# A change to a kernel

A Trainium2 kernel in Tile. Each change is traced through the code before it is run; then its result is given, and at the end why.

## The inputs

From the reference program:

~~~python
D_MODEL = 1024
BATCH = 1
SEQ = 256
DEPTH = 1
DEC_BATCH = 1
DEC_SEQ = 256
PAST_LEN = 128
GRID_W = 64
NA_HEADS = 16
NA_HEAD_DIM = 64
NA_WIDTH = NA_HEADS * NA_HEAD_DIM
WIN_R = 8
WIN_C = 16
QCB = WIN_C
KCB = 2 * WIN_C
NCB = GRID_W // QCB
SSD_EXPAND = 2
D_INNER = SSD_EXPAND * D_MODEL
SSD_HEAD_DIM = 64
SSD_HEADS = D_INNER // SSD_HEAD_DIM
SSD_GROUPS = 8
SSD_STATE = 128
SSD_CONV = 5
SSD_CHUNK = 128
CONV_CH = D_INNER + 2 * SSD_GROUPS * SSD_STATE
MEM_TOKENS = 256
MEM_HEADS = 4
MEM_HEAD_DIM = 256
MEM_WIDTH = MEM_HEADS * MEM_HEAD_DIM
N_BRANCH = 3
D_FF = 2816
IN_SIZES = (NA_WIDTH, NA_WIDTH, NA_WIDTH, MEM_WIDTH, D_INNER, CONV_CH, 2 * SSD_HEADS, N_BRANCH * D_MODEL)
IN_WIDTH = 3 * NA_WIDTH + MEM_WIDTH + D_INNER + CONV_CH + 2 * SSD_HEADS + N_BRANCH * D_MODEL
RMS_EPS = 1e-6
NEG_INF = -1e30
kernel_name = 'hybrid_na_ssd_memory_encoder'
_first_inputs = setup_inputs
_narrow_inputs = setup_inputs
~~~

The reference program's inputs, by name, type and shape:

~~~text
x_prompt: float32 [1, 256, 1024]
x_sample: float32 [1, 256, 1024]
mem_prompt: float32 [1, 256, 1024]
mem_sample: float32 [1, 256, 1024]
ffn1_norm: float32 [1, 1024]
ffn1_w_gate: float32 [1, 1024, 2816]
ffn1_w_up: float32 [1, 1024, 2816]
ffn1_w_down: float32 [1, 2816, 1024]
mix_norm: float32 [1, 1024]
w_in: float32 [1, 1024, 13376]
na_q_norm: float32 [1, 64]
na_k_norm: float32 [1, 64]
na_rpb: float32 [1, 16, 15, 31]
conv_w: float32 [1, 5, 4096]
conv_b: float32 [1, 4096]
dt_bias_f: float32 [1, 32]
dt_bias_b: float32 [1, 32]
a_log_f: float32 [1, 32]
a_log_b: float32 [1, 32]
ssd_d: float32 [1, 32]
ssd_norm: float32 [1, 2048]
mem_norm: float32 [1, 1024]
w_mem_kv: float32 [1, 1024, 2048]
mem_q_norm: float32 [1, 256]
mem_k_norm: float32 [1, 256]
w_br_na: float32 [1, 1024, 1024]
w_br_ssd: float32 [1, 2048, 1024]
w_br_mem: float32 [1, 1024, 1024]
w_out: float32 [1, 1024, 1024]
ffn2_norm: float32 [1, 1024]
ffn2_w_gate: float32 [1, 1024, 2816]
ffn2_w_up: float32 [1, 1024, 2816]
ffn2_w_down: float32 [1, 2816, 1024]
~~~

## The kernel

This version passes the check below. Parts that the changes do not touch are left out, as marked.

~~~python
from collections import deque
import numpy as np
import concourse.bass as bass
from concourse import mybir
F32 = mybir.dt.float32
F32R = mybir.dt.float32r
I32 = mybir.dt.int32
AF = mybir.ActivationFunctionType
ALU = mybir.AluOpType
AX = mybir.AxisListType
PSUM = bass.MemoryType.PSUM
D = 1024
NT = 512
KD = 8
DFF = 2816
HALF = 11
EPS = 1e-6
MAGIC = float(0x5F3759DF)
NEG = -1e30
KEY0 = (0, 8, 24, 32)
STRIP0 = (16, 8, 8, 0)
COL_V, COL_QM, COL_Z, COL_X, COL_B, COL_C, COL_DT, COL_G = (
    2048, 3072, 4096, 6144, 8192, 9216, 10240, 10304)
def make_plan():
    s = []
    def a(kind, key, mat, col, ks=((0, 8),), m=128):
        s.append((kind, key, [(mat, k0, nk, col, m) for k0, nk in ks]))
    def quad(kind, q, mat, col):
        for c in range(4):
            s.append((kind, (q, c), [(mat, 2 * c, 2, col, 512)]))
# ... lines 31 to 38 left out
    def gate(br, j):
        a("gate", (br, j), "w_in", COL_G + 1024 * ("na", "ssd", "mem").index(br) + 128 * j)
    def branch(br, j):
        a("br", (br, j), "w_br_" + br, 128 * j, ks=((0, 8), (8, 8)) if br == "ssd" else ((0, 8),))
# ... lines 43 to 45 left out
    quad("vm", 0, "w_mem_kv", 1024)
    quad("vm", 1, "w_mem_kv", 1536)
    quad("qm", 0, "w_in", COL_QM)
    quad("qm", 1, "w_in", COL_QM + 512)
    quad("v", 0, "w_in", COL_V)
    quad("v", 1, "w_in", COL_V + 512)
    for hf in range(2):
        quad("q", hf, "w_in", 512 * hf)
        quad("k", hf, "w_in", 1024 + 512 * hf)
    for j in range(8):
# ... lines 56 to 68 stand in the diff
        gate("ssd", j)
    for j in range(8):
        branch("ssd", j)
    for m in range(8):
        a("wo", m, "w_out", m * 128)
    ffn("ffn2")
    return s
PLAN = make_plan()
CHUNKS = [c for _, _, cs in PLAN for c in cs]
OFFS = np.concatenate([[0], np.cumsum([128 * nk * m for _, _, nk, _, m in CHUNKS])])
WTOTAL = int(OFFS[-1])
PCOLS = {}
_n = 0
for _name, _w in (("ffn1", 8), ("mix", 8), ("mem", 8), ("ffn2", 8), ("cw", 160), ("cb", 32), ("qn", 1), ("kn", 1),
                  ("mqn", 2), ("mkn", 2), ("sn", 16), ("dd", 16), ("dtb", 1), ("al", 1)):
# ... lines 84 to 90 stand in the diff
        nc = self.nc
        self.T, self.V, self.S, self.G = nc.tensor, nc.vector, nc.scalar, nc.gpsimd
        pool = lambda name, bufs, **kw: ctx.enter_context(tc.tile_pool(name=name, bufs=bufs, **kw))
        self.pc = pool("pc", 1)
        self.pg = pool("pg", 67)
        self.pb = pool("pb", 6)
        self.pw = pool("pw", 3)
        self.ps_ = pool("psm", 12)
        self.pm = pool("pm", 5, space=PSUM)
        self.pd = pool("pd", 3, space=PSUM)
        self.dr = pool("dr", 1, space=bass.MemoryType.DRAM)
        self.uid = 0
# ... lines 103 to 109 stand in the diff
        self.uid += 1
        return f"{p}{self.uid}"
    def g(self, dt=F32, p="g", shape=(128, 512)):
        return self.pg.tile(list(shape), dt, tag="g", name=self.name(p))
    def big(self, p="b"):
        return self.pb.tile([128, 1024], F32, tag="b", name=self.name(p))
    def small(self, n, p="s"):
        return self.ps_.tile([128, n], F32, tag="s%d" % (8 if n <= 8 else 32), name=self.name(p))
    def bank(self, p="m"):
        return self.pm.tile([128, 512], F32, tag="m", name=self.name(p))
    def sbank(self, p="d"):
        return self.pd.tile([128, 512], F32, tag="d", name=self.name(p))
# ... lines 122 to 136 stand in the diff
        self.tt(lo, x, hi.bitcast(F32), ALU.subtract)
    def split_tile(self, x, p):
        hi, lo = self.g(F32R, p + "h"), self.g(F32R, p + "l")
        self.S.copy(hi, x)
        self.sub_hi(lo, x, hi)
        return hi, lo
    def split_gain(self, x, gain, p):
        hi, lo = self.g(F32R, p + "h"), self.g(F32R, p + "l")
        self.act(hi, x, AF.Copy, scale=gain)
        self.stt(lo, x, gain, hi.bitcast(F32), ALU.mult, ALU.subtract)
# ... lines 147 to 158 stand in the diff
            i = self.n_dma
            _, _, nk, _, m = CHUNKS[i]
            if m == 64 or m == 128 or m == 512:
                n = nk * m
            t = self.pw.tile([128, 1024], F32, tag="raw", name=self.name("wr"))
            src = self.a["w"][int(OFFS[i]):int(OFFS[i + 1])].rearrange("(p n) -> p n", p=128)
            self.nc.sync.dma_start(out=t[:, :n], in_=src)
            self.raw[i] = t
            self.n_dma += 1
            if self.n_dma - self.n_split > 2:
                break
        while self.n_split < min(ci + 3, len(CHUNKS)):
            i = self.n_split
            _, _, nk, _, m = CHUNKS[i]
            n = nk * m
            if i not in self.raw:
                self.ahead(ci)
                continue
            t = self.raw.pop(i)
            hi = self.pw.tile([128, 1024], F32R, tag="hi", name=self.name("wh"))
            lo = self.pw.tile([128, 1024], F32R, tag="lo", name=self.name("wl"))
            self.S.copy(hi[:, :n], t[:, :n])
            self.tt(lo[:, :n], t[:, :n], hi[:, :n].bitcast(F32), ALU.subtract)
            v = lambda z: z[:, :n].rearrange("p (k m) -> p k m", k=nk)
            self.split[i] = (v(hi), v(lo))
# ... lines 184 to 207 stand in the diff
            f()
    def run(self):
        self.setup()
        ci = 0
        for kind, key, chunks in PLAN:
            pre = getattr(self, "pre_" + kind, None)
            if pre:
                pre(key)
            evac = getattr(self, "do_" + kind)(key, list(range(ci, ci + len(chunks))))
            ci += len(chunks)
            if not self.hold:
# ... lines 219 to 225 stand in the diff
        self.consts = self.pc.tile([128, NCONST], F32, name="consts")
        self.params = self.pc.tile([128, NPAR], F32, name="params")
        S = self.S
        S.dma_start(out=self.params, in_=self.a["params"])
        self.x = []
        for k in range(KD):
            t = self.g(p="x")
            S.dma_start(out=t, in_=self.a["xT"][:, k, :])
# ... lines 234 to 243 stand in the diff
        self.scr_x = self.dr.tile([KD, 128, NT], F32, name="scr_x")
        self.scr_v = self.dr.tile([NT, D], F32, name="scr_v")
        self.scr_r = self.dr.tile([2, 32, 2, 256], F32, name="scr_r")
        self.scr_o = self.dr.tile([16, 128, NT], F32, name="scr_o")
        self.ahead(-1)
        self.xs_start("ffn1")
        for k in range(KD):
            self.x_tile(k)
        c0 = PCOLS["sn"]
        self.ts(self.half, self.params[:, c0:c0 + 32], 0.5, ALU.mult)
    def xs_start(self, which):
        self.xg, self.acc, self.gname = [], None, which
    def sq_tile(self, x):
        q = self.g(p="sq")
        self.act(q, x, AF.Square)
        if self.acc is None:
            self.acc = q
        else:
            self.tt(self.acc, self.acc, q, ALU.add)
    def x_tile(self, k):
        self.xg.append(self.split_gain(self.x[k], self.par(self.gname, k), "xg"))
        self.sq_tile(self.x[k])
# ... lines 266 to 282 stand in the diff
            self.T.matmul(ps[:, s], self.ones, dg[:, s], start=True, stop=True)
        return ps
    def t_R(self, acc):
        ps = self.rows_to_cols(acc)
        dg = self.spread(self.rsqrt(ps[:, 0:4], 4, 1.0 / D))
        yield
        ps = self.spread_mm(dg)
        self.R = self.g(p="R")
        self.V.tensor_copy(self.R, ps)
        self.hold = False
    def unit(self, cis, xs, m=128):
        ps = self.bank()
        n = sum(CHUNKS[c][2] for c in cis)
        i = 0
        for c in cis:
            self.ahead(c)
            wh, wl = self.split.pop(c)
            for kk in range(CHUNKS[c][2]):
                xh, xl = xs[i]
                self.T.matmul(ps[:m], wh[:, kk, :], xh, start=i == 0, stop=False)
                self.T.matmul(ps[:m], wh[:, kk, :], xl, start=False, stop=False)
                self.T.matmul(ps[:m], wl[:, kk, :], xh, start=False, stop=i == n - 1)
                i += 1
        return ps
    def quad(self, key, cis, xs):
        _, c = key
        if c == 0:
            self.qb = [self.bank("q") for _ in range(4)]
        ci, = cis
        self.ahead(ci)
        wh, wl = self.split.pop(ci)
        order = [(kk, t) for kk in range(2) for t in range(4)] if c < 3 else [(kk, t) for t in range(4) for kk in range(2)]
        for kk, t in order:
            k = 2 * c + kk
            xh, xl = (z[:, t * 128:(t + 1) * 128] for z in xs[k])
            self.T.matmul(self.qb[t], xh, wh[:, kk, :], start=k == 0, stop=False)
            self.T.matmul(self.qb[t], xl, wh[:, kk, :], start=False, stop=False)
            self.T.matmul(self.qb[t], xh, wl[:, kk, :], start=False, stop=k == KD - 1)
        return self.qb if c == 3 else None
    def do_g(self, key, cis):
# ... lines 323 to 325 left out
        ps = self.unit(cis, self.xg)
        def evac():
            t = self.g(p="gp")
            self.tt(t, ps, self.R, ALU.mult)
            s = self.g(p="sl")
            self.act(s, t, AF.Silu)
            self.tt(s, s, self.R, ALU.mult)
            self.sR = s
        return evac
    def do_u(self, key, cis):
        f, j = key
        ps = self.unit(cis, self.xg)
        def evac():
            t = self.g(p="h")
            self.tt(t, ps, self.sR, ALU.mult)
            self.h.append(self.split_tile(t, "h"))
        return evac
    def pre_d(self, key):
        f, hf, m = key
# ... lines 345 to 351 stand in the diff
        f, hf, m = key
        ps = self.unit(cis, self.h)
        def evac():
            x = self.x[m]
            self.stt(x, ps, 0.5, x, ALU.mult, ALU.add)
            if hf == 1:
                if f == "ffn1":
                    self.sq_tile(x)
                    if m == 7:
                        self.later("u", self.t_u(self.acc))
                else:
                    self.G.dma_start(out=self.a["out"][m], in_=x)
        return evac
    def t_mem(self):
# ... lines 366 to 372 stand in the diff
        for k in range(KD):
            self.mg.append(self.split_gain(raw[k], self.par("mem", k), "mg"))
            q = self.g(p="mq")
            self.act(q, raw[k], AF.Square)
            if acc is None:
                acc = q
            else:
                self.tt(acc, acc, q, ALU.add)
# ... lines 381 to 386 stand in the diff
        yield from self.t_R(acc)
        yield
        self.u = []
        for k in range(KD):
            t = self.g(p="ut")
            self.stt(t, self.x[k], self.par("mix", k), self.R, ALU.mult, ALU.mult)
            self.u.append(self.split_tile(t, "u"))
            self.G.dma_start(out=self.scr_x[k], in_=self.x[k])
            if k % 2:
                yield
# ... lines 397 to 399 left out
    def do_km(self, key, cis):
        qb = self.quad(key, cis, self.mg)
        if qb is None:
            return None
        q = key[0]
        def evac():
            raw = []
            for t in range(4):
                r = self.g(p="kr")
                self.act(r, qb[t], AF.Copy, scale=self.rm[:, t:t + 1])
                raw.append(r)
            self.later(("km", q), self.t_qkm(raw, "mkn", self.o.setdefault("km", {}), q))
        return evac
    def do_vm(self, key, cis):
        qb = self.quad(key, cis, self.mg)
        if qb is None:
            return None
        def evac():
            for t in range(4):
                r = self.g(p="vm")
                self.act(r, qb[t], AF.Copy, scale=self.rm[:, t:t + 1])
# ... lines 421 to 424 left out
    def do_qm(self, key, cis):
        qb = self.quad(key, cis, self.u)
        if qb is None:
            return None
        q = key[0]
        def evac():
            raw = []
            for t in range(4):
                r = self.g(p="qr")
                self.S.copy(r, qb[t])
                raw.append(r)
            self.later(("qm", q), self.t_qkm(raw, "mqn", self.o.setdefault("qm", {}), q))
            for h in (2 * q, 2 * q + 1):
                for b in range(2):
                    self.later(("am", h, b), self.t_am(h, b), (("qm", q), ("km", q)))
        return evac
    def t_qkm(self, raw, gain, dst, q):
        ss = self.small(8, "ss")
        for t in range(4):
            for h in range(2):
# ... lines 445 to 450 stand in the diff
                self.ts(v, v, r[:, 2 * t + h:2 * t + h + 1], ALU.mult)
        yield
        for ct in range(4):
            ps = self.sbank("tr")
            for t in range(4):
                s = slice(t * 128, (t + 1) * 128)
                self.T.transpose(ps[:, s], raw[t][:, ct * 128:(ct + 1) * 128], self.ident)
            o = self.g(p="qkT")
            self.ts(o, ps, self.par(gain, ct % 2), ALU.mult)
            dst[4 * q + ct] = o
            if ct % 2:
                yield
    def t_am(self, h, b):
        qT, kT = self.o["qm"], self.o["km"]
        bs = slice(b * 256, (b + 1) * 256)
        ps = self.sbank("am")
        for qt in range(2):
            for ct in range(2):
                self.T.matmul(ps[:, qt * 256:(qt + 1) * 256],
                              qT[2 * h + ct][:, b * 256 + qt * 128:b * 256 + (qt + 1) * 128],
                              kT[2 * h + ct][:, bs], start=ct == 0, stop=ct == 1)
        mx, nm, sm, rc = (self.small(2, "mx") for _ in range(4))
        self.V.tensor_reduce(out=mx, in_=ps.rearrange("p (q k) -> p q k", q=2), op=ALU.max, axis=AX.X)
        self.ts(nm, mx, -1.0 / 16, ALU.mult)
        p = self.g(p="pm")
        for qt in range(2):
            self.act(p[:, qt * 256:(qt + 1) * 256], ps[:, qt * 256:(qt + 1) * 256], AF.Exp,
                     scale=1.0 / 16, bias=nm[:, qt:qt + 1], accum_out=sm[:, qt:qt + 1])
        self.V.reciprocal(rc, sm)
        for qt in range(2):
            v = p[:, qt * 256:(qt + 1) * 256]
            self.ts(v, v, rc[:, qt:qt + 1], ALU.mult)
        yield
        ps = self.sbank("amT")
        for kt in range(2):
            for qt in range(2):
                self.T.transpose(ps[:, kt * 256 + qt * 128:kt * 256 + (qt + 1) * 128],
                                 p[:, qt * 256 + kt * 128:qt * 256 + (kt + 1) * 128], self.ident)
        pT = self.g(p="pmT")
        self.S.copy(pT, ps)
        yield
        ps = self.sbank("amo")
        for ct in range(2):
            c0 = (h % 2) * 256 + ct * 128
            for kt in range(2):
                self.T.matmul(ps[:, ct * 256:(ct + 1) * 256], self.o[("vm", h // 2, 2 * b + kt)][:, c0:c0 + 128],
                              pT[:, kt * 256:(kt + 1) * 256], start=kt == 0, stop=kt == 1)
        for ct in range(2):
            k = ("om", 2 * h + ct)
            if k not in self.o:
                self.o[k] = (self.g(F32R, "omh"), self.g(F32R, "oml"))
            hi, lo = self.o[k]
            v = ps[:, ct * 256:(ct + 1) * 256]
            self.S.copy(hi[:, bs], v)
            self.sub_hi(lo[:, bs], v, hi[:, bs])
    def do_v(self, key, cis):
        qb = self.quad(key, cis, self.u)
        if qb is None:
            return None
        q = key[0]
        def evac():
# ... lines 512 to 518 stand in the diff
        if qb is None:
            return None
        q = key[0]
        def evac():
            raw = []
            for t in range(4):
                r = self.g(p=which + "r")
                self.S.copy(r, qb[t])
                raw.append(r)
            self.o[(which, q)] = raw
            self.later((which, q), self.t_qkn(raw))
            if which == "k":
                for pr in range(4 * q, 4 * q + 4):
                    self.later(("na", pr), self.t_na(pr), (("q", q), ("k", q)))
        return evac
    def do_k(self, key, cis):
        return self.do_q(key, cis, "k")
    def t_qkn(self, raw):
        ss = self.small(32, "ns")
        for t in range(4):
            j = self.g(p="jn")
            self.act(j, raw[t], AF.Square)
# ... lines 541 to 546 stand in the diff
    def t_na(self, pr):
        V, S, T = self.V, self.S, self.T
        hf, lp = divmod(pr, 4)
        vt = self.big("nv").rearrange("p (b n c) -> p b n c", b=2, n=4)
        sv = self.scr_v
# ... lines 552 to 560 stand in the diff
        ps = self.sbank("qT")
        for t in range(4):
            T.transpose(ps[:, t * 128:(t + 1) * 128], self.o[("q", hf)][t][:, cs], self.ident)
        qv = qbd.rearrange("p (b n h r c) -> p b n h r c", b=2, n=4, h=2, r=4)
        pv = ps.rearrange("p (b r n c) -> p b n r c", b=2, r=4, n=4)
        for h in range(2):
            rows = slice(64 * h, 64 * h + 64)
            for b in range(2):
                for n in range(0, 4, 4):
                    self.ts(qv[rows, b, :, h, :, :], pv[rows, b], self.par("qn", 0, rows), ALU.mult)
        yield
        ps = self.sbank("kT")
        for t in range(4):
            T.transpose(ps[:, t * 128:(t + 1) * 128], self.o[("k", hf)][t][:, cs], self.ident)
        kT = self.g(p="kT")
        self.act(kT, ps, AF.Copy, scale=self.par("kn"))
        bias = self.g(p="bi")
        bv = bias.rearrange("p (n r k) -> p n r k", n=4, r=4)
        sv4 = st[:, :192].rearrange("p (r k) -> p r k", r=4)
        for n in range(4):
            self.tt(bv[:, n], sv4[:, :, STRIP0[n]:STRIP0[n] + 32],
                    self.namask[:, n:n + 1, :].to_broadcast([128, 4, 32]), ALU.add)
        yield
        hi, lo = self.g(F32R, "onh"), self.g(F32R, "onl")
        self.o[("on", pr)] = (hi, lo)
        q4 = qbd.rearrange("p (b n q) -> p b n q", b=2, n=4)
        for b in range(2):
            ps = self.sbank("ns")
            kv = kT[:, b * 256:(b + 1) * 256].rearrange("p (r k) -> p r k", r=4)
            for n in range(4):
                T.matmul(ps[:, n * 128:(n + 1) * 128].rearrange("p (r k) -> p r k", r=4), q4[:, b, n, :],
                         kv[:, :, KEY0[n]:KEY0[n] + 32], start=True, stop=True)
            t_ = self.g(p="nt")
            self.stt(t_, ps, 0.125, bias, ALU.mult, ALU.add)
            mx, sm, rc = (self.small(4, "nm") for _ in range(3))
            V.tensor_reduce(out=mx, in_=t_.rearrange("p (n k) -> p n k", n=4), op=ALU.max, axis=AX.X, negate=True)
            for n in range(4):
                v = t_[:, n * 128:(n + 1) * 128]
                self.act(v, v, AF.Exp, bias=mx[:, n:n + 1], accum_out=sm[:, n:n + 1])
            V.reciprocal(rc, sm)
            for n in range(4):
                v = t_[:, n * 128:(n + 1) * 128]
                self.ts(v, v, rc[:, n:n + 1], ALU.mult)
            yield
            ps = self.sbank("nT")
            for n in range(4):
                T.transpose(ps[:, n * 128:(n + 1) * 128], t_[:, n * 128:(n + 1) * 128], self.ident)
            pT = self.g(p="npT")
            S.copy(pT, ps)
            yield
            ps = self.sbank("no")
            for n in range(4):
                T.matmul(ps[:, n * 128:(n + 1) * 128], vt[:, b, n, :], pT[:, n * 128:(n + 1) * 128], start=True, stop=True)
            for h in range(2):
                rows = slice(64 * h, 64 * h + 64)
                ov = ps[rows].rearrange("p (n h q) -> p n h q", n=4, h=2)[:, :, h, :].rearrange("p n (r c) -> p n r c", r=4)
                dst = lambda z: z[rows, b * 256:(b + 1) * 256].rearrange("p (r n c) -> p n r c", r=4, n=4)
                S.copy(dst(hi), ov)
                self.tt(dst(lo), ov, dst(hi).bitcast(F32), ALU.subtract)
            if b == 0:
                yield
    def do_gate(self, key, cis):
        br, j = key
        ps = self.unit(cis, self.u)
        def evac():
            t = self.g(p="tg")
            self.act(t, ps, AF.Tanh, scale=0.5)
            self.o[("gate", br, j)] = t
        return evac
    def pre_br(self, key):
# ... lines 631 to 633 left out
        if br == "mem":
            self.require(*[("am", h, b) for h in range(4) for b in range(2)])
            self.xo = [self.o.pop(("om", k)) for k in range(8)]
        elif br == "na":
            self.require(*[("na", p) for p in range(8)])
            self.xo = [self.o.pop(("on", k)) for k in range(8)]
        else:
            self.evacuate()
            self.u = None
            self.require("os")
            self.xo = self.os
# ... lines 645 to 651 stand in the diff
        ps = self.unit(cis, self.xo)
        def evac():
            t = self.o.pop(("gate", br, j))
            if br == "mem":
                self.merged[j] = self.g(p="mg")
                self.stt(self.merged[j], t, 1.0, ps, ALU.add, ALU.mult)
                return
            self.stt(t, t, 1.0, ps, ALU.add, ALU.mult)
            m = self.merged[j]
            self.tt(m, m, t, ALU.add)
            if br == "ssd":
# ... lines 663 to 669 left out
    def do_wo(self, m, cis):
        ps = self.unit(cis, self.merged)
        def evac():
            self.stt(self.x[m], ps, 0.5, self.x[m], ALU.mult, ALU.add)
# ... lines 674 to 679 left out
    def do_dt(self, key, cis):
        ps = self.unit(cis, self.u, m=64)
        def evac():
            self.later("dt", self.t_dt(ps))
        return evac
    def t_dt(self, ps):
        V, S, T = self.V, self.S, self.T
        r = slice(0, 64)
        v, m, e, z, w = (self.g(p="dt") for _ in range(5))
        self.act(v[r], ps[r], AF.Identity, bias=self.par("dtb", 0, r))
        self.ts(m[r], v[r], 0.0, ALU.max)
        self.stt(e[r], v[r], -1.0, v[r], ALU.mult, ALU.min)
        self.act(e[r], e[r], AF.Exp)
        self.ts(w[r], e[r], 2.0, ALU.add)
        V.reciprocal(w[r], w[r])
        self.tt(z[r], e[r], w[r], ALU.mult)
        yield
        self.tt(w[r], z[r], z[r], ALU.mult)
        self.ts(e[r], w[r], 1.0 / 15, ALU.mult)
        for k in (13, 11, 9, 7, 5, 3):
            self.stt(e[r], e[r], 1.0 / k, w[r], ALU.add, ALU.mult)
        self.stt(e[r], e[r], 1.0, z[r], ALU.add, ALU.mult)
        self.stt(v[r], e[r], 2.0, m[r], ALU.mult, ALU.add)
        ea = self.small(2, "ea")
        self.act(ea[r, 0:1], self.par("al", 0, r), AF.Exp)
        self.ts(w[r], v[r], ea[r, 0:1], ALU.mult, -1.0, ALU.mult)
        yield
        ps = self.sbank("dtT")
        for t in range(4):
            s = slice(t * 128, (t + 1) * 128)
            T.transpose(ps[:, t * 128:t * 128 + 64], v[r, s], self.ident[r, 0:64])
            T.transpose(ps[:, t * 128 + 64:(t + 1) * 128], w[r, s], self.ident[r, 0:64])
        tk = self.pc.tile([128, 4, 128], F32, name="tokd")
        V.tensor_copy(tk.rearrange("p t c -> p (t c)"), ps)
        self.tok = tk
        yield
# ... lines 716 to 724 stand in the diff
        for d in range(2):
# ... lines 726 to 735 stand in the diff
        ps = self.unit(cis, self.u)
        def evac():
            y = self.g(p="cv")
            cw = lambda k: self.par("cw", 5 * ct + k)
            self.act(y, ps, AF.Identity, scale=cw(2), bias=self.par("cb", ct))
            yv, pv = (z.rearrange("p (b l) -> p b l", b=2) for z in (y, ps))
            for k in (0, 1, 3, 4):
                d = k - 2
                o = slice(max(0, -d), 256 - max(0, d))
                i = slice(max(0, d), 256 - max(0, -d))
                self.stt(yv[:, :, o], pv[:, :, i], cw(k), yv[:, :, o], ALU.mult, ALU.add)
            t = self.g(p="ct")
# ... lines 748 to 753 stand in the diff
        ps = self.unit(cis, self.u)
        def evac():
            t = self.g(p="zt")
# ... lines 757 to 774 stand in the diff
        for i in range(2):
            ps = self.sbank("xT")
            for t in range(4):
                s = slice(t * 128, (t + 1) * 128)
                T.transpose(ps[:, s], xs[i][:, s], self.ident)
            x = self.g(p="xt")
# ... lines 781 to 855 stand in the diff
            self.later("os", self.t_os())
    def t_os(self):
# ... lines 858 to 864 stand in the diff
def layer_kernel(tc, aps):
    from contextlib import ExitStack
    with ExitStack() as ctx:
        lay = Layer(tc, ctx, aps)
        with tc.manual_schedule():
            lay.run()
def layout(inp):
    f = lambda n: np.asarray(inp[n], dtype=np.float32)
    mats = {n: f(n)[0] for n in ("ffn1_w_gate", "ffn1_w_up", "ffn1_w_down", "w_in", "w_mem_kv", "w_br_na", "w_br_ssd",
                                 "w_br_mem", "w_out", "ffn2_w_gate", "ffn2_w_up", "ffn2_w_down")}
    w = np.empty((WTOTAL,), np.float32)
    for (mat, k0, nk, col, m), o0, o1 in zip(CHUNKS, OFFS[:-1], OFFS[1:]):
        blk = mats[mat][k0 * 128:(k0 + nk) * 128, col:col + m].reshape(nk, 128, m)
        w[o0:o1].reshape(128, nk, m)[:] = blk.transpose(1, 0, 2)
    def chan(a, b):
        t = np.concatenate([f(a)[0], f(b)[0]], axis=0).T
        return np.ascontiguousarray(t.reshape(KD, 128, NT).transpose(1, 0, 2))
    p = np.zeros((128, NPAR), np.float32)
    def put(name, arr):
        p[:arr.shape[0], PCOLS[name]:PCOLS[name] + arr.shape[1]] = arr
    cols = lambda v: v.reshape(-1, 128).T
# ... lines 886 to 889 left out
    put("cw", f("conv_w")[0].reshape(5, 32, 128).transpose(2, 1, 0).reshape(128, 160))
    put("cb", cols(f("conv_b")[0]))
    put("qn", np.tile(f("na_q_norm")[0], 2)[:, None])
    put("kn", np.tile(f("na_k_norm")[0], 2)[:, None])
    put("mqn", cols(f("mem_q_norm")[0]))
    put("mkn", cols(f("mem_k_norm")[0]))
    put("sn", cols(f("ssd_norm")[0]))
    put("dd", cols(np.repeat(f("ssd_d")[0], 64)))
    put("dtb", np.concatenate([f("dt_bias_f")[0], f("dt_bias_b")[0]])[:, None])
    put("al", np.concatenate([f("a_log_f")[0], f("a_log_b")[0]])[:, None])
# ... lines 900 to 906 stand in the diff
    qcol = n[None, :] * 16 + (i % 16)[:, None]
# ... lines 908 to 914 stand in the diff
    rel = np.clip(np.arange(48)[None] - (i % 16)[:, None] - 1, 0, 30)
    row = np.arange(4)[None] - r[:, None] + 7
    strip = np.stack([rpb[(2 * pr + h)[:, None, None], row[:, :, None], rel[:, None, :]] for pr in range(8)])
    return {"w": w, "xT": chan("x_prompt", "x_sample"), "memT": chan("mem_prompt", "mem_sample"), "params": p,
            "consts": c, "strip": np.ascontiguousarray(strip.reshape(8, 128, 192))}
def build(arrays):
    import concourse.bacc as bacc
    import concourse.tile as tile
    nc = bacc.Bacc("TRN2", target_bir_lowering=False, num_devices=1)
# ... lines 924 to 928 left out
def kernel(**inputs):
# ... lines 930 to 933 left out
    y = np.asarray(r.results[0]["out_0"]).reshape(D, NT)
    t = np.ascontiguousarray(y.T)
    return t[None, :256].copy(), t[None, 256:].copy()
~~~

## The check

Each version is built for the chip and then run in the instruction-level simulator with its race detector on. The run must end, and the outputs must be finite and agree with the reference within bounds. A version can fail by a data race, a semaphore race, a deadlock, NaN or inf, wrong values, a read of memory that it has not written, or a refusal by the build. The simulator fills memory that was never written with NaN and refuses most reads of bytes that still belong to an earlier tile. Tile gives a tile its slot at its first write; tiles of one tag take their slots in the order in which the code first writes them, while other ready work may be reordered; a deadlock over slots is found when the kernel is built. The race detector takes semaphore waits and drains, with what follows from them, as order. Queue order serves between TensorE's matmuls and transposes, except in the row-tile case below; on another engine it does not order a compute instruction's write after an earlier compute instruction's read, whatever the distance. It also counts as data races, when nothing orders them, two engines on one PSUM bank and 32-partition quadrant, reads included; two matmuls from different row tiles of one tiling mode into one bank and quadrant; and two Pool instructions in which different Q7 cores both read or both write the same 16 partitions, the cores being counted from each operand's start partition. A wait on an engine's compute instruction covers its earlier compute instructions. Most reads of SBUF or PSUM bytes last written under another tensor's name are refused, padding included.

## Change 1, to the kernel above

~~~diff
--- before.py
+++ after.py
@@ -56,13 +56,14 @@
         gate("mem", j)
         branch("mem", j)
     a("dt", 0, "w_in", COL_DT, m=64)
+    light = [(f, j) for j in range(8) for f in (gate, branch)]
     for g in range(8):
-        a("conv", (g, 16 + g), "w_in", COL_B + 128 * g)
-        a("conv", (g, 24 + g), "w_in", COL_C + 128 * g)
-        gate("na", g)
-        a("conv", (g, 2 * g), "w_in", COL_X + 256 * g)
-        a("conv", (g, 2 * g + 1), "w_in", COL_X + 256 * g + 128)
-        branch("na", g)
+        for i, (ct, col) in enumerate(((16 + g, COL_B + 128 * g), (24 + g, COL_C + 128 * g), (2 * g, COL_X + 256 * g),
+                                       (2 * g + 1, COL_X + 256 * g + 128))):
+            a("conv", (g, ct), "w_in", col)
+            if i in (0, 2) and light:
+                f, j = light.pop(0)
+                f("na", j)
         a("z", (g, 0), "w_in", COL_Z + 256 * g)
         a("z", (g, 1), "w_in", COL_Z + 256 * g + 128)
     for j in range(8):
@@ -84,7 +85,7 @@
     PCOLS[_name] = _n
     _n += _w
 NPAR = _n
-NCONST = 128 * 7
+NCONST = 128 * 6
 class Layer:
     def __init__(self, tc, ctx, aps):
         self.tc, self.nc, self.a = tc, tc.nc, aps
@@ -103,7 +104,8 @@
         self.pending = []
         self.hold = False
         self.queue, self.active, self.done = deque(), [], set()
-        self.width, self.steps = 2, 2
+        self.width = 3
+        self.chain = deque()
         self.raw, self.split = {}, {}
         self.n_dma = self.n_split = 0
     def name(self, p):
@@ -122,15 +124,22 @@
     def par(self, name, i=0, rows=slice(0, 128)):
         c = PCOLS[name] + i
         return self.params[rows, c:c + 1]
+    def link(self, n=1):
+        while n and self.chain:
+            self.chain.popleft()()
+            n -= 1
     def tt(self, out, a, b, op):
         self.V.tensor_tensor(out=out, in0=a, in1=b, op=op)
+        self.link()
     def ts(self, out, a, s1, op0, s2=None, op1=None):
         if op1 is None:
             self.V.tensor_scalar(out=out, in0=a, scalar1=s1, scalar2=None, op0=op0)
         else:
             self.V.tensor_scalar(out=out, in0=a, scalar1=s1, scalar2=s2, op0=op0, op1=op1)
+        self.link()
     def stt(self, out, a, s, b, op0, op1):
         self.V.scalar_tensor_tensor(out=out, in0=a, scalar=s, in1=b, op0=op0, op1=op1)
+        self.link()
     def act(self, out, x, f, **kw):
         self.S.activation(out=out, in_=x, func=f, **kw)
     def sub_hi(self, lo, x, hi):
@@ -147,12 +156,14 @@
         return hi, lo
     def rsqrt(self, src, n, inv):
         v, y, t = self.small(n, "v"), self.small(n, "y"), self.small(n, "t")
-        self.ts(v, src, inv, ALU.mult, EPS, ALU.add)
-        self.ts(y.bitcast(I32), v.bitcast(I32), -0.5, ALU.mult, MAGIC, ALU.add)
+        V, add = self.V, self.chain.append
+        add(lambda: V.tensor_scalar(out=v, in0=src, scalar1=inv, scalar2=EPS, op0=ALU.mult, op1=ALU.add))
+        add(lambda: V.tensor_scalar(out=y.bitcast(I32), in0=v.bitcast(I32), scalar1=-0.5, scalar2=MAGIC,
+                                    op0=ALU.mult, op1=ALU.add))
         for _ in range(3):
-            self.tt(t, y, y, ALU.mult)
-            self.stt(t, t, -0.5, v, ALU.mult, ALU.mult)
-            self.stt(y, t, 1.5, y, ALU.add, ALU.mult)
+            add(lambda: V.tensor_tensor(out=t, in0=y, in1=y, op=ALU.mult))
+            add(lambda: V.scalar_tensor_tensor(out=t, in0=t, scalar=-0.5, in1=v, op0=ALU.mult, op1=ALU.mult))
+            add(lambda: V.scalar_tensor_tensor(out=y, in0=t, scalar=1.5, in1=y, op0=ALU.add, op1=ALU.mult))
         return y
     def ahead(self, ci):
         while self.n_dma < min(ci + 5, len(CHUNKS)):
@@ -184,24 +195,25 @@
             self.n_split += 1
     def later(self, key, gen, need=()):
         self.queue.append((key, gen, need))
-    def step(self, n):
-        for _ in range(n):
-            while len(self.active) < self.width and self.queue and all(k in self.done for k in self.queue[0][2]):
-                key, gen, _ = self.queue.popleft()
-                self.active.append((key, gen))
-            if not self.active:
-                return
-            key, gen = self.active.pop(0)
+    def step(self):
+        for item in list(self.active) + [None] * self.width:
+            if item is None:
+                if len(self.active) >= self.width or not self.queue:
+                    return
+                if not all(k in self.done for k in self.queue[0][2]):
+                    return
+                item = self.queue.popleft()
+                self.active.append(item)
             try:
-                next(gen)
-                self.active.append((key, gen))
+                next(item[1])
             except StopIteration:
-                self.done.add(key)
+                self.done.add(item[0])
+                self.active.remove(item)
     def require(self, *keys):
         while not all(k in self.done for k in keys):
             if self.pending:
                 self.evacuate()
-            self.step(1)
+            self.step()
     def evacuate(self):
         p, self.pending = self.pending, []
         for f in p:
@@ -219,7 +231,7 @@
                 self.evacuate()
             if evac:
                 self.pending.append(evac)
-            self.step(self.steps)
+            self.step()
         self.evacuate()
     def setup(self):
         nc = self.nc
@@ -234,10 +246,9 @@
             self.x.append(t)
         S.dma_start(out=self.consts, in_=self.a["consts"])
         c = lambda i, n=1: self.consts[:, 128 * i:128 * (i + n)]
-        self.ident, self.ones, self.le, self.ge, self.legel, self.gt, self.lt = (
-            c(0), c(1), c(2), c(3), c(2, 2), c(4), c(5))
-        self.namask = c(6).rearrange("p (n k) -> p n k", n=4)
-        self.lots = self.pc.tile([128, 4, 96], F32, name="lots")
+        self.ident, self.ones, self.le, self.ge, self.lege, self.gele = c(0), c(1), c(2), c(3), c(2, 2), c(3, 2)
+        self.namask = c(5).rearrange("p (n k) -> p n k", n=4)
+        self.lots = self.pc.tile([128, 4, 64], F32, name="lots")
         self.half = self.pc.tile([128, 32], F32, name="half")
         self.merged = [None] * 8
         self.o = {}
@@ -266,17 +277,21 @@
         if k == KD - 1:
             self.hold = True
             self.later(("R", self.gname), self.t_R(self.acc), ())
-    def rows_to_cols(self, acc):
+    def rows_to_cols(self, *accs):
         ps = self.sbank("sum")
         for t in range(4):
-            self.T.matmul(ps[:, t:t + 1], acc[:, t * 128:(t + 1) * 128], self.ones[:, 0:1], start=True, stop=True)
+            for i, acc in enumerate(accs):
+                self.T.matmul(ps[:, t:t + 1], acc[:, t * 128:(t + 1) * 128], self.ones[:, 0:1],
+                              start=i == 0, stop=i == len(accs) - 1)
         return ps
     def spread(self, col):
         dg = self.g(p="dg")
         for t in range(4):
-            self.ts(dg[:, t * 128:(t + 1) * 128], self.ident, col[:, t:t + 1], ALU.mult)
+            self.chain.append(lambda t=t: self.V.tensor_scalar(
+                out=dg[:, t * 128:(t + 1) * 128], in0=self.ident, scalar1=col[:, t:t + 1], scalar2=None, op0=ALU.mult))
         return dg
     def spread_mm(self, dg):
+        self.link(99)
         ps = self.sbank("R")
         for t in range(4):
             s = slice(t * 128, (t + 1) * 128)
@@ -345,7 +360,6 @@
         if m == 0:
             self.evacuate()
             if f == "ffn1" and hf == 1:
-                self.width, self.steps = 1, 2
                 self.later("mem", self.t_mem())
                 self.acc = None
     def do_d(self, key, cis):
@@ -366,7 +380,7 @@
         raw = []
         for k in range(KD):
             t = self.g(p="mr")
-            self.G.dma_start(out=t, in_=self.a["memT"][:, k, :])
+            self.nc.sync.dma_start(out=t, in_=self.a["memT"][:, k, :])
             raw.append(t)
         yield
         self.mg, acc = [], None
@@ -381,6 +395,7 @@
             yield
         ps = self.rows_to_cols(acc)
         y = self.rsqrt(ps[:, 0:4], 4, 1.0 / D)
+        self.link(99)
         self.rm = self.pc.tile([128, 4], F32, name="rm")
         self.V.tensor_copy(self.rm, y)
     def t_u(self, acc):
@@ -445,6 +460,7 @@
                 j = self.g(p="jk")
                 self.act(j[:, :256], raw[t][:, h * 256:(h + 1) * 256], AF.Square, accum_out=ss[:, 2 * t + h:2 * t + h + 1])
         r = self.rsqrt(ss, 8, 1.0 / 256)
+        self.link(99)
         for t in range(4):
             for h in range(2):
                 v = raw[t][:, h * 256:(h + 1) * 256]
@@ -512,7 +528,7 @@
             for t in range(4):
                 r = self.g(p="vr")
                 self.S.copy(r, qb[t])
-                self.G.dma_start(out=self.scr_v[t * 128:(t + 1) * 128, q * 512:(q + 1) * 512], in_=r)
+                self.S.dma_start(out=self.scr_v[t * 128:(t + 1) * 128, q * 512:(q + 1) * 512], in_=r)
         return evac
     def do_q(self, key, cis, which="q"):
         qb = self.quad(key, cis, self.u)
@@ -541,6 +557,7 @@
             self.V.tensor_reduce(out=ss[:, 8 * t:8 * t + 8], in_=j.rearrange("p (h d) -> p h d", h=8), op=ALU.add, axis=AX.X)
         yield
         r = self.rsqrt(ss, 32, 1.0 / 64)
+        self.link(99)
         for t in range(4):
             v = raw[t].rearrange("p (h d) -> p h d", h=8)
             self.tt(v, v, r[:, 8 * t:8 * t + 8].unsqueeze(2).to_broadcast([128, 8, 64]), ALU.mult)
@@ -552,9 +569,9 @@
         for b in range(2):
             for n in range(4):
                 src = bass.AP(sv.tensor, sv.offset + (b * 256 + KEY0[n]) * D + pr * 128, [[64 * D, 4], [D, 32], [1, 128]])
-                self.G.dma_start(out=vt[:, b, n, :], in_=src)
+                self.nc.sync.dma_start(out=vt[:, b, n, :], in_=src)
         st = self.g(p="st")
-        self.G.dma_start(out=st[:, :192], in_=self.a["strip"][pr])
+        self.nc.sync.dma_start(out=st[:, :192], in_=self.a["strip"][pr])
         qbd = self.big("qbd")
         self.G.memset(qbd, 0.0)
         cs = slice(lp * 128, (lp + 1) * 128)
@@ -645,7 +662,7 @@
             self.x = []
             for k in range(KD):
                 t = self.g(p="x2")
-                self.G.dma_start(out=t, in_=self.scr_x[k])
+                self.nc.sync.dma_start(out=t, in_=self.scr_x[k])
                 self.x.append(t)
     def do_br(self, key, cis):
         br, j = key
@@ -716,9 +733,10 @@
         rs = self.g(p="rs").rearrange("p (b l) -> p b l", b=2)
         for b in range(2):
             ps = self.sbank("row")
+            pv = ps.rearrange("p (c d l) -> p c d l", c=2, d=2)
             for c in range(2):
-                T.matmul(ps[r, c * 256:(c + 1) * 256], tk[:, 2 * b + c, 64:128], self.legel, start=True, stop=True)
-            pv = ps.rearrange("p (c d l) -> p c d l", c=2, d=2)
+                T.matmul(pv[r, c], tk[:, 2 * b + c, 64:128], self.lege, start=True, stop=False)
+                T.matmul(pv[r, c, 1 - c], tk[:, 2 * b + 1 - c, 64:128], self.ones, start=False, stop=True)
             for d in range(2):
                 q = slice(32 * d, 32 * d + 32)
                 V.tensor_copy(rs[q, b, :].rearrange("p (c l) -> p c l", c=2), pv[q, :, d, :])
@@ -726,10 +744,14 @@
             self.G.dma_start(out=self.scr_r[:, :, d, :].rearrange("b h l -> h b l"), in_=rs[32 * d:32 * d + 32])
         yield
         ps = self.sbank("loc")
-        pv = ps[:, :384].rearrange("p (t c) -> p t c", t=4)
-        for t in range(4):
-            for i, (tri, d) in enumerate(((self.le, 0), (self.ge, 1), (self.lt, 1) if t % 2 else (self.gt, 0))):
-                T.matmul(pv[:, t, 32 * i:32 * i + 32], tri, tk[:, t, 64 + 32 * d:96 + 32 * d], start=True, stop=True)
+        pv = ps[:, :256].rearrange("p (t c) -> p t c", t=4)
+        for t in range(4):
+            for d, tri in enumerate((self.le, self.ge)):
+                o, i = pv[:, t, 32 * d:32 * d + 32], slice(64 + 32 * d, 96 + 32 * d)
+                other = t % 2 != d
+                T.matmul(o, tri, tk[:, t, i], start=True, stop=not other)
+                if other:
+                    T.matmul(o, self.ones, tk[:, t ^ 1, i], start=False, stop=True)
         V.tensor_copy(self.lots, pv)
     def do_conv(self, key, cis):
         g, ct = key
@@ -748,6 +770,8 @@
             self.act(t, y, AF.Tanh, scale=0.5)
             self.stt(y, t, 1.0, y, ALU.add, ALU.mult)
             self.o[("cv", ct)] = y
+            if ct == 2 * g + 1:
+                self.later(("ssd", g), self.t_ssd(g), ("dt",))
         return evac
     def do_z(self, key, cis):
         g, i = key
@@ -757,18 +781,17 @@
             self.act(t, ps, AF.Tanh, scale=0.5)
             self.stt(t, t, 1.0, ps, ALU.add, ALU.mult)
             self.o[("z", g, i)] = t
-            if i == 1:
-                self.later(("ssd", g), self.t_ssd(g), ("dt",))
         return evac
     def rows(self, g, i, b):
         t = self.big("rw")
         sr = self.scr_r
         src = bass.AP(sr.tensor, sr.offset + (b * 32 + 4 * g + 2 * i) * 512, [[0, 128], [1, 1024]])
-        self.G.dma_start(out=t, in_=src)
+        self.nc.sync.dma_start(out=t, in_=src)
         return t.rearrange("p (h d l) -> p h d l", h=2, d=2)
     def t_ssd(self, g):
         V, S, T = self.V, self.S, self.T
-        rw = {(0, 0): self.rows(g, 0, 0)}
+        order = [(0, 0), (0, 1), (1, 0), (1, 1)]
+        rw = {order[0]: self.rows(g, 0, 0), order[1]: self.rows(g, 0, 1)}
         xs = [self.o.pop(("cv", 2 * g + i)) for i in range(2)]
         bm, cm = self.o.pop(("cv", 16 + g)), self.o.pop(("cv", 24 + g))
         xt = []
@@ -781,75 +804,76 @@
             S.copy(x, ps)
             xt.append(x)
         yield
-        rw[(0, 1)] = self.rows(g, 0, 1)
-        ca, cb = [], self.g(p="cbb").rearrange("p (b c l) -> p b c l", b=2, c=2)
+        ca, cb = [], self.g(p="cb").rearrange("p (b c l) -> p b c l", b=2, c=2)
+        two = lambda m: m.rearrange("p (c l) -> p c l", c=2)
         for b in range(2):
             ps = self.sbank("CB")
             for st in range(2):
                 T.matmul(ps[:, st * 256:(st + 1) * 256], bm[:, b * 256 + st * 128:b * 256 + (st + 1) * 128],
                          cm[:, b * 256:(b + 1) * 256], start=True, stop=True)
             pv = ps.rearrange("p (k l) -> p k l", k=4)
-            c = self.g(p="cba").rearrange("p (k l) -> p k l", k=4)
-            tri = lambda m: m.unsqueeze(1).to_broadcast([128, 2, 128])
-            self.stt(c[:, 0:4:3, :], pv[:, 0:4:3, :], 0.125, tri(self.le), ALU.mult, ALU.mult)
-            self.stt(cb[:, b], pv[:, 0:4:3, :], 0.125, tri(self.ge), ALU.mult, ALU.mult)
+            c = self.g(p="ca").rearrange("p (k l) -> p k l", k=4)
+            self.stt(c[:, 0:4:3, :], pv[:, 0:4:3, :], 0.125, two(self.lege), ALU.mult, ALU.mult)
+            self.stt(cb[:, b], pv[:, 0:4:3, :], 0.125, two(self.gele), ALU.mult, ALU.mult)
             self.act(c[:, 1:3, :], pv[:, 1:3, :], AF.Copy, scale=0.125)
             ca.append(c)
         yield
-        y = []
-        order = [(0, 0), (0, 1), (1, 0), (1, 1)]
-        pend = None
-        for n, (i, b) in enumerate(order):
-            if n + 2 < 4:
-                rw[order[n + 2]] = self.rows(g, *order[n + 2])
-            r = rw.pop((i, b))
-            ws = []
+        def weights(i, b):
+            r, out = rw.pop((i, b)), []
             for hp in range(2):
                 h = 4 * g + 2 * i + hp
                 t0, t1 = 2 * b, 2 * b + 1
                 dt = lambda t, d: self.tok[:, t, 32 * d + h:32 * d + h + 1]
-                lc = lambda t, k: self.lots[:, t, 32 * k + h:32 * k + h + 1]
-                e, f = (self.g(p="ef").rearrange("p (k l) -> p k l", k=4) for _ in range(2))
+                lc = lambda t, d: self.lots[:, t, 32 * d + h:32 * d + h + 1]
+                e, f = self.g(p="e"), self.g(p="f").rearrange("p (k l) -> p k l", k=4)
+                e2 = self.g(p="e2")[:, :256]
                 rf, rb = r[:, hp, 0, :], r[:, hp, 1, :]
-                a, z = slice(0, 128), slice(128, 256)
-                self.ts(e[:, 0], rf[:, a], lc(t0, 0), ALU.subtract)
-                self.ts(e[:, 3], rf[:, z], lc(t1, 0), ALU.subtract)
-                self.ts(e[:, 1], rf[:, z], lc(t0, 2), ALU.add)
-                self.ts(e[:, 2], rb[:, a], lc(t1, 2), ALU.add)
-                self.stt(e[:, 0], rb[:, a], lc(t0, 1), e[:, 0], ALU.subtract, ALU.min)
-                self.stt(e[:, 3], rb[:, z], lc(t1, 1), e[:, 3], ALU.subtract, ALU.min)
-                self.act(e, e, AF.Exp)
+                self.act(e[:, :256], rf, AF.Relu, scale=-1.0, bias=lc(t0, 0))
+                self.act(e[:, 256:], rb, AF.Relu, scale=-1.0, bias=lc(t1, 1))
+                self.act(e2[:, :128], rb[:, :128], AF.Relu, scale=-1.0, bias=lc(t0, 1))
+                self.act(e2[:, 128:], rf[:, 128:], AF.Relu, scale=-1.0, bias=lc(t1, 0))
                 self.ts(f[:, 0:2], ca[b][:, 0:2], dt(t0, 0), ALU.mult)
-                self.ts(f[:, 2], ca[b][:, 2], dt(t1, 1), ALU.mult)
-                self.ts(f[:, 3], ca[b][:, 3], dt(t1, 0), ALU.mult)
+                self.ts(f[:, 2:4], ca[b][:, 2:4], dt(t1, 1), ALU.mult)
                 self.stt(f[:, 0], cb[:, b, 0], dt(t0, 1), f[:, 0], ALU.mult, ALU.add)
-                self.stt(f[:, 3], cb[:, b, 1], dt(t1, 1), f[:, 3], ALU.mult, ALU.add)
-                self.tt(f, f, e, ALU.mult)
-                ws.append(f)
-            yield
-            if b == 0:
-                yb = self.sbank("y")
-            for st in range(2):
-                for hp in range(2):
-                    T.matmul(yb[64 * hp:64 * hp + 64, b * 256:(b + 1) * 256],
-                             xt[i][:, (2 * b + st) * 128 + 64 * hp:(2 * b + st) * 128 + 64 * hp + 64],
-                             ws[hp][:, 2 * st:2 * st + 2, :], start=st == 0, stop=st == 1)
-            if b == 1:
+                self.stt(f[:, 3], cb[:, b, 1], dt(t1, 0), f[:, 3], ALU.mult, ALU.add)
+                ev = e.rearrange("p (k l) -> p k l", k=4)
+                self.tt(ev[:, 0:4:3, :], ev[:, 0:4:3, :], two(e2), ALU.max)
+                self.act(e, e, AF.Exp, scale=-1.0)
+                self.tt(f, f, ev, ALU.mult)
+                out.append(f)
+            return out
+        ws, y = {}, []
+        yb = None
+        for n in range(6):
+            if n < 2:
+                rw[order[n + 2]] = self.rows(g, *order[n + 2])
+            if n >= 2:
+                i, b = order[n - 2]
+                w = ws.pop((i, b))
+                if b == 0:
+                    yb = self.sbank("y")
+                for st in range(2):
+                    for hp in range(2):
+                        T.matmul(yb[64 * hp:64 * hp + 64, b * 256:(b + 1) * 256],
+                                 xt[i][:, (2 * b + st) * 128 + 64 * hp:(2 * b + st) * 128 + 64 * hp + 64],
+                                 w[hp][:, 2 * st:2 * st + 2, :], start=st == 0, stop=st == 1)
+            if n < 4:
+                ws[order[n]] = weights(*order[n])
+            if n in (3, 5):
                 v = xs[i]
                 c = 16 + 2 * g + i
                 self.stt(v, v, self.half[:, c:c + 1], yb, ALU.mult, ALU.add)
                 self.tt(v, v, self.o.pop(("z", g, i)), ALU.mult)
                 q = self.g(p="yq")
                 self.act(q, v, AF.Square)
-                y.append((v, q))
-        self.tt(y[0][1], y[0][1], y[1][1], ALU.add)
-        yield
-        ps = self.rows_to_cols(y[0][1])
+                y.append(q)
+            yield
+        ps = self.rows_to_cols(*y)
         dg = self.spread(self.rsqrt(ps[:, 0:4], 4, 1.0 / 1024))
         yield
         ps = self.spread_mm(dg)
         for i in range(2):
-            v = y[i][0]
+            v = xs[i]
             self.stt(v, v, self.half[:, 2 * g + i:2 * g + i + 1], ps, ALU.mult, ALU.mult)
             self.G.dma_start(out=self.scr_o[2 * g + i], in_=v)
         if g == 7:
@@ -858,7 +882,7 @@
         self.os = []
         for k in range(16):
             t = self.g(p="or")
-            self.G.dma_start(out=t, in_=self.scr_o[k])
+            self.nc.sync.dma_start(out=t, in_=self.scr_o[k])
             self.os.append(self.split_tile(t, "os"))
             if k % 2:
                 yield
@@ -900,7 +924,7 @@
     i = np.arange(128)
     c = np.zeros((128, NCONST), np.float32)
     tri = [i[:, None] == i[None], np.ones((128, 128)), i[:, None] <= i[None], i[:, None] >= i[None],
-           i[:, None] > i[None], i[:, None] < i[None]]
+           i[:, None] <= i[None]]
     for k, t in enumerate(tri):
         c[:, 128 * k:128 * (k + 1)] = t
     n, kc = np.arange(4), np.arange(32)
@@ -908,7 +932,7 @@
     kcol = np.array(KEY0)[:, None] + kc[None]
     start = np.clip(qcol - 8, 0, 48)
     ok = (kcol[None] >= start[:, :, None]) & (kcol[None] < start[:, :, None] + 16)
-    c[:, 768:896] = np.where(ok, 0.0, NEG).reshape(128, 128)
+    c[:, 640:768] = np.where(ok, 0.0, NEG).reshape(128, 128)
     rpb = f("na_rpb")[0]
     h = i // 64
     r = i // 16 % 4
~~~

### Trace

1. Hunks in order.
   - PLAN: `light` spreads gate/branch "na" between convs.
   - `NCONST` 7 to 6 blocks.
   - `width = 3`, new `chain`, and `link()` in `tt`/`ts`/`stt`.
   - `rsqrt` and `spread` append closures; `spread_mm` flushes.
   - `step()` advances every active task once.
   - Consts are renamed, and `lots` is [128,4,64].
   - `rows_to_cols(*accs)` is new.
   - The width 1 setting is removed.
   - The memT, vt, strip, x2, rows and or loads move to sync; the scr_v stores move to scalar.
   - `row` and `loc` sums now cover 256 positions.
   - ssd is queued at conv 2g+1.
   - `t_ssd` gets new decay arithmetic and a six-trip loop.
   - The host constants follow.

2. PLAN. Each g calls four convs with pops at i = 0 and 2, so gate g and branch g. Eight groups use all 16 entries, gate before branch. Conv weight columns are unchanged, and `layout` is built from the same CHUNKS.

3. Constants. `tri` fills blocks 0..4: ident, ones, le, ge, le. `lege = c(2, 2)` is le|ge, and `gele = c(3, 2)` is ge|le. The mask goes to 640:768, which is `c(5)`. Six blocks are 768 columns, equal to NCONST. The removed gt/lt have no reader in the changed code.

4. Chain: can a deferred value be read before it is emitted? `t_qkm`, `t_qkn` and `t_mem` call `link(99)` right after `rsqrt`. `t_R` and `t_ssd` yield, then `spread_mm` calls `self.link(99)` before the matmul on dg. At most 8+4 closures belong to one task, and the deque is FIFO, so several tasks' entries keep their order. `lambda t=t` binds the index. `link` runs the raw `V.` calls, so there is no recursion.

5. Does the deferred read of the "sum" bank starve `pd` (3 slots)? ssd g at its ninth step emits sum, read by the first closure. The next ssd's first step takes two "xT" banks with `S.copy` only: three slots in all. The next helper call (`self.tt` in `ahead` or an evac) pops the read. `yb` lives from n=2 to n=3 and n=4 to n=5. With 8 PLAN items per group and 10 steps per ssd, only steps 9 and 10 overlap steps 1 and 2, where no `yb` is live. This closes.

6. Step order. New tasks start in queue order and all ssd tasks have equal length, so ssd 7 ends last. Its `later("os")` therefore comes after every scr_o store is emitted. Head waits: na waits for q/k and ssd for dt, each queued earlier.

7. z timing. ssd g is queued in the evac run at item z0, where step 1 also runs. z0 is evacuated at item z1, and z1 one item later, before step 3 (n=0). The first pop of z is at n=3, step 6. The `require` for na comes at branch na 0, before ssd 0 is queued. For g=7 the gates supply the items, and `pre_br` evacuates before requiring "os".

8. Pool g, 67 slots: three t_na tasks now run at once. Number q0's first item 1. k0's task ends at item 10 and na0..2 start there, running steps 1..8 at items 10..17. na3 starts at 17, na4 and na5 at 18, na6 at 24, na7 at 25. At item 26 live tiles are u 16, om 16, merged 4, on 12, k half one 4, gate 1, and na temporaries 3+3: 59. At item 27 q/k are dead: u 16, om 16, merged 5, on 12, gate 1, temporaries about 8: 58. Item 20: 16+16+1+6+8+1+9 = 57. It is tight, but under 67. This assumes the am backlog has drained; three am tasks advance per item, so by this estimate it has drained around k0's first items.

9. g during ssd: u 16, on 16, merged 8 = 40. One ssd holds xs 2, xt 2, ca 2, cb 1, z 2, f 4, plus e, f and e2 temporaries, about 15. The next convs, gate and temporaries add about 7, giving 62. os: merged 8, gates 8, os 32, x2 8 = 56 plus or tiles, with u and on dead.

10. Pool b, 6 slots: three na tasks hold vt and qbd each, 6 in all. na3 writes its vt after na0's last step is emitted, so the wait points backwards in the code. ssd holds at most three rw tiles.

11. Sync queue. Weight loads can queue behind a load waiting for a slot or for scr data. Those waits are met by instructions emitted earlier, whose weights were loaded earlier still. None of the moved DMAs casts or accumulates, so HWDGE may carry them. DRAM ordering stays with Tile's tracking through `scr_v`, `scr_r`, `scr_x`, `scr_o`. Destinations keep partitions in dim 0.

12. `row` matmuls. c=0 writes d0 and d1 of chunk 0 with start, then adds chunk 1's total to d=1. c=1 adds chunk 0's total to d=0. The start of c=1 clears bits of the whole bank, as the Trainium skill's PSUM page states, but c=0's sums are complete and keep their data. The d columns not named by the second matmul are named by no matmul with `stop=True`; the same page says `last_mm` has no observable effect on hardware, which does not say how the simulator takes them. `loc`: other is true for t even, d=1 and t odd, d=0, and `t ^ 1` stays in the same batch. Each pair is completed before the next start.

13. Decay. Blocks k are (source, target) = (0,0),(0,1),(1,0),(1,1). e holds relu(lf(t0)-rf) for k=0,1 and relu(lb(t1)-rb) for k=2,3. e2 holds the backward part for k=0 and the forward part for k=3. Sums are negative and monotone, so the direction that does not apply gives 0 and max picks the other; exp(-e) is at most 1. No inf arises.

14. Masks. ca[0]=le with dt(t0,0), and cb[0]=ge with dt(t0,1). ca[3]=ge with dt(t1,1), and cb[1]=le with dt(t1,0). f[1] is forward and f[2] backward. The diagonal gets both, as before. `e` is fully written before Exp, `e2` covers 256 columns, and `two(e2)` matches [128,2,128].

15. Six-trip loop. n=0 and n=1 compute weights; n=2 uses order[0]; n=3 uses order[1] and finishes i=0; n=5 finishes i=1. rows for order[2] and [3] come at n=0 and 1, before their weights at n=2 and 3. `weights` has its own i and b, so the outer i is intact. `rows_to_cols(*y)` accumulates two squares per column, start at i=0, adjacent in PE order. Only one PSUM operand appears in each Vector instruction.

16. Weighing. No certain fault was met. The riskiest points are g-slot pressure and the deferred sum bank; the counts in steps 5 and 8 close both. Partly hidden lines (pre-steps for "mem" and "u") cannot be checked. The forecast is a pass.

Verdict before the run: it passes the check (chance of passing: 77 in 100).

### Result

The version passed the check.

## Why change 1 passed

A near version produced NaN or inf:

~~~text
NonfiniteError: dt.float32@rw1293_6780_set:[[1024, 128], [1, 256]]_acted has 3807 nonfinite elements, 11.6180419921875%
~~~

From that version to this one:

~~~diff
--- before.py
+++ after.py
@@ -753,5 +753,5 @@
                 if other:
                     T.matmul(o, self.ones, tk[:, t ^ 1, i], start=False, stop=True)
-        self.ts(self.lots, pv, -1.0, ALU.mult)
+        V.tensor_copy(self.lots, pv)
     def do_conv(self, key, cis):
         g, ct = key
@@ -829,8 +829,8 @@
                 e2 = self.g(p="e2")[:, :256]
                 rf, rb = r[:, hp, 0, :], r[:, hp, 1, :]
-                self.act(e[:, :256], rf, AF.Exp, bias=lc(t0, 0))
-                self.act(e[:, 256:], rb, AF.Exp, bias=lc(t1, 1))
-                self.act(e2[:, :128], rb[:, :128], AF.Exp, bias=lc(t0, 1))
-                self.act(e2[:, 128:], rf[:, 128:], AF.Exp, bias=lc(t1, 0))
+                self.act(e[:, :256], rf, AF.Relu, scale=-1.0, bias=lc(t0, 0))
+                self.act(e[:, 256:], rb, AF.Relu, scale=-1.0, bias=lc(t1, 1))
+                self.act(e2[:, :128], rb[:, :128], AF.Relu, scale=-1.0, bias=lc(t0, 1))
+                self.act(e2[:, 128:], rf[:, 128:], AF.Relu, scale=-1.0, bias=lc(t1, 0))
                 self.ts(f[:, 0:2], ca[b][:, 0:2], dt(t0, 0), ALU.mult)
                 self.ts(f[:, 2:4], ca[b][:, 2:4], dt(t1, 1), ALU.mult)
@@ -838,5 +838,6 @@
                 self.stt(f[:, 3], cb[:, b, 1], dt(t1, 0), f[:, 3], ALU.mult, ALU.add)
                 ev = e.rearrange("p (k l) -> p k l", k=4)
-                self.tt(ev[:, 0:4:3, :], ev[:, 0:4:3, :], two(e2), ALU.min)
+                self.tt(ev[:, 0:4:3, :], ev[:, 0:4:3, :], two(e2), ALU.max)
+                self.act(e, e, AF.Exp, scale=-1.0)
                 self.tt(f, f, ev, ALU.mult)
                 out.append(f)
~~~

The likeliest break is the decay in `weights`. One row tile serves every source/target pair, so half of each diagonal block has the direction that does not apply, where row minus source sum is positive and can be large. The near version set `self.ts(self.lots, pv, -1.0, ALU.mult)` and took `AF.Exp` of row plus that bias directly. Its message names an activation over an `rw` tile with pattern `[1024, 128], [1, 256]` and 3807 nonfinite elements: one of the two 256-wide calls on `rf` or `rb`; the message does not say which. The later `ALU.min` would have picked the finite factor, but inf had already been written.

The passing code keeps `lots` unnegated and writes `AF.Relu, scale=-1.0, bias=lc(t0, 0)`, which is max(L - row, 0). The wrong direction becomes 0, `ALU.max` keeps the applicable exponent, and `self.act(e, e, AF.Exp, scale=-1.0)` is at most 1. On the diagonal blocks this equals the old minimum exactly in mathematics. The deciding rule comes from the check and message: nonfinite values fail on the way, not only in the output.

On a chip. No chip run of this version is shown, and a pass in the simulator leaves that open.

The trace in hindsight. The forecast was right. Step 13 decided it: it names the Relu zero, the max and the bound exp(-e) at most 1, which is what the near version lacked.

Step 4 is false in "At most 8+4 closures belong to one task": `rsqrt` appends 2 + 3·3 = 11 and `spread` 4, so 15. `self.link(99)` still covers it.

Step 8 rests on an estimate that the am backlog had drained; step 16 names hidden pre-steps. The pass settles the slot doubts of steps 5, 8 and 10 for the build, though not the counts themselves.

To carry over. When a masked or two-direction decay is reworked, check the exponent in the direction that will be discarded before the Exp runs; a min or mask after it is too late where the check rejects nonfinite intermediates.
